# A change to a kernel

A Trainium2 kernel in raw Bass. Each change is traced through the code before it is run; then its result is given, and at the end why.

## The inputs

From the reference program:

~~~python
D_MODEL = 1024
BATCH = 1
SEQ = 512
DEPTH = 2
GRID_W = 64
CTX_LEN = 256
MIX_W = D_MODEL
DA_HEAD_DIM = 64
DA_W = MIX_W // 2
DA_HEADS = DA_W // (2 * DA_HEAD_DIM)
FN_W = MIX_W - DA_W
FN_GROUPS = 4
FN_GW = FN_W // FN_GROUPS
Q_BLOCK = 128
ROPE_THETA = 10000.0
ROPE_AXIS_DIM = DA_HEAD_DIM // 2
HY_FILTER_EMB = 33
HY_FILTER_HIDDEN = 64
HY_DECAY_TARGET = 1e-2
HY_FAST_DECAY = 0.3
HY_SLOW_DECAY = 1.5
FFN_HIDDEN = ((8 * D_MODEL // 3 + 127) // 128) * 128
N_MOD = 6
LN_EPS = 1e-5
F32 = jnp.float32
N_MIXERS = 2
N_HEADS = 8
HEAD_DIM = D_MODEL // N_HEADS
CHUNK = 64
N_GROUPS = 4
EXPERTS_PER_GROUP = 8
N_EXPERTS = N_GROUPS * EXPERTS_PER_GROUP
TOP_K = 2
D_EXPERT = D_MODEL // 2
MOE_BLOCK = 128
EPS = 1e-6
_drawn_inputs = setup_inputs
def setup_inputs(seed=0):
    out = dict(first_inputs(seed))
    for name, value in second_inputs(seed + 1).items():
        if name != "x":
            out[name + "_2"] = value
    return out
def setup_inputs(seed=0):
    import zlib
    import numpy as np
    out = dict(_drawn_inputs(seed))
    spreads = {}
    factors = {'ffn_conv_b': 3.782,
     'da_lam_q2': 2.94,
     'da_subln_g': 8.0,
     'hy_conv_b': 3.182,
     'hy_f_b1': 3.11,
     'hy_f_freq': 4.501,
     'ctx_2': 3.297,
     'c_ctx_2': 4.459,
     'onorm_a_2': 3.862}
    for name, (base, spread) in spreads.items():
        noise = np.random.default_rng([zlib.crc32(name.encode()), seed]).standard_normal(out[name].shape)
        drawn = base * np.exp(spread * noise) if base else spread * noise
        out[name] = jnp.asarray(drawn.astype(out[name].dtype))
    for name, factor in factors.items():
        out[name] = (out[name] * factor).astype(out[name].dtype)
    return out
~~~

## The kernel

This version passes the check below. Parts that the changes do not touch are left out, as marked.

~~~python
import math
from contextlib import ExitStack
import numpy as np
import concourse.bass as bass
from concourse import mybir
F32 = mybir.dt.float32
F32R = mybir.dt.float32r
I32 = mybir.dt.int32
U32 = mybir.dt.uint32
ALU = mybir.AluOpType
ACT = mybir.ActivationFunctionType
AX = mybir.AxisListType
ds = bass.ds
P = 128
# ... lines 15 to 17 left out
TC = 256
# ... lines 19 to 27 left out
NTA = NT + NTC
KEYS = TC + T
# ... lines 30 to 32 left out
BLOCKS = 2 * T // P + EXPERTS
# ... lines 34 to 58 left out
def _const_layout():
    at = 0
    for name, n in (("ident", P), ("ones", P), ("one_over_d", P), ("one_over_p", P), ("swap", P),
                    ("cum_f", P), ("cum_b", P), ("before", P), ("eps", 8),
# ... lines 63 to 67 left out
def _constants():
# ... lines 69 to 73 left out
    put("ident", j == i)
# ... lines 75 to 78 left out
    put("cum_f", j <= i)
    put("cum_b", j >= i)
# ... lines 81 to 106 left out
    pair = np.stack([np.cos(ph.T), np.sin(ph.T)])[:, :, 0:T // 2].reshape(2, 2, P, 2, T // 2)
    pair = pair.transpose(2, 0, 3, 1, 4).reshape(P, -1)
# ... lines 109 to 117 left out
    out = {"const": c, "masks": masks, "rope": rope, "fm_cs": cs, "fm_l": fl, "hy_fwd": fwd, "hy_pair": pair,
           "hy_back": back, "hy_z": z, "hy_decay": decay}
    return {k: np.ascontiguousarray(v, dtype=np.float32) for k, v in out.items()}
class Core:
# ... lines 122 to 128 left out
        self.ps = stack.enter_context(nc.psum_tensor("psum", [P, 8, 512], F32))
# ... lines 130 to 145 left out
    def sem(self, name):
        return self.stack.enter_context(self.nc.semaphore(name))
# ... lines 148 to 151 left out
    def view(self, at, *dims):
        n = int(np.prod(dims))
        v = self.columns(at, n)
        if len(dims) == 1:
            return v
        names = "abcde"[:len(dims)]
        return v.rearrange(f"p ({' '.join(names)}) -> p {' '.join(names)}", **dict(zip(names[:-1], dims[:-1])))
    def rounded(self, v):
        return bass.AP(tensor=self.typed[v.tensor.name], offset=v.offset, ap=v.ap)
    def score(self, half):
        return self.ps.rearrange("p b n -> p (b n)")[:, 1024 * half:1024 * half + KEYS]
    def pair(self, bank, n):
        return self.ps.rearrange("p b n -> p (b n)")[:, 512 * bank:512 * bank + n]
    def const(self, name):
        a, n = _CONST_COLS[name]
        return self.columns(CONST0 + a, n)
# ... lines 168 to 188 left out
    def load_slab(self, sp, n):
        if n >= SLOTS:
            sp.wait_ge(self.slab_out[n % SLOTS], n // SLOTS)
        for (off, dims), src in self.slabs[n][0]:
            sp.dma_start(self.view(RING0 + (n % SLOTS) * SLOT + off, *dims), src)\
# ... lines 194 to 210 left out
class Stage:
# ... lines 212 to 217 left out
    def sync(self, sp): pass
# ... lines 219 to 224 left out
    def wait(self, act):
        act.wait_ge(self.loaded, self.base + 16)
class Modulation(Stage):
    def __init__(self, core, layer, w, bias, cond, cond_ctx, acc=None, slabs=(0, 12)):
# ... lines 229 to 240 left out
        self.turned, self.turned0 = core.shared("mod_turned", self.before(self.slabs))
# ... lines 242 to 269 left out
    def tensor_slab(self, pe, s):
# ... lines 271 to 273 left out
        for i, (_, col) in enumerate(self.jobs[s]):
            pe.wait_ge(self.summed, self.base + q + i + 1 - ahead)
            for j in range(4):
                ins = pe.matmul(c.ps[:, 7, col + j:col + j + 1], self.own(s, i)[:, P * j:P * j + P],
                                c.const("ones")[:, 0:1], start=True, stop=True)
# ... lines 279 to 313 left out
def spread(dve, root, few):
    return dve.transpose(root, few.unsqueeze(2).to_broadcast([P, few.shape[1], 32]))
class Norm(Stage):
    def __init__(self, core, src, dst, tokens, centre, scale, shift, scratch=None, after=None):
# ... lines 318 to 321 left out
        self.after, self.next, self.beside = after, None, None
# ... lines 323 to 345 left out
    def mean_tile(self, pe, k):
        self.wait_tile(pe, k)
        ins = pe.matmul(self.c.ps[:, 0, 0:self.t], self.c.const("one_over_d"), self.src[:, k, :],
# ... lines 349 to 351 left out
    def var_tile(self, pe, k):
        pe.wait_ge(self.act, self.act0 + k + 1)
        ins = pe.matmul(self.c.ps[:, self.bank, 0:self.t], self.c.const("one_over_d"),
# ... lines 355 to 409 left out
    def scalar(self, act):
# ... lines 411 to 425 left out
        for k in range(KD):
            act.wait_ge(self.dve, self.dve_inv + k + 1)
            v = self.dst[:, k, :]
            if self.shift is None:
                ins = act.activation(v, v, ACT.Copy, scale=self.scale(k))
# ... lines 431 to 440 left out
def high(c, act, out, v):
    return act.activation(c.rounded(out), v, ACT.Copy)
# ... lines 443 to 446 left out
        ins = pe.matmul(out, c.rounded(w), c.rounded(x), start=(start and i == 0), stop=(stop and i == 2))
# ... lines 448 to 560 left out
A_V = A_K + HEADS * KEYS
# ... lines 562 to 566 left out
A_PT = A_P + 2 * KEYS
# ... lines 568 to 572 left out
class Opening(Stage):
# ... lines 574 to 585 left out
        self.centred, self.turned, self.normed_c = (0, KD), (2 * KD + 1, 2 * KD + 2), 2 * KD + 2
# ... lines 587 to 595 left out
    def mean(self, pe, i):
        n = (T, TC)[i]
        for k in range(KD):
            if i == 0 and k % 2 == 0:
                pe.wait_ge(self.x_in[k // 2], 16)
            ins = pe.matmul(self.c.ps[:, 2 * i, 0:n], self.c.const("one_over_d"), self.src[i][:, k, :],
                            start=(k == 0), stop=(k == KD - 1))
        ins.then_inc(self.summed, 1)
    def variance(self, pe, i):
        n = (T, TC)[i]
        for k in range(KD):
            pe.wait_ge(self.act, self.squared[i] + k + 1)
            ins = pe.matmul(self.c.ps[:, 2 * i + 1, 0:n], self.c.const("one_over_d"), self.squares[i][:, k, :],
                            start=(k == 0), stop=(k == KD - 1))
        ins.then_inc(self.summed, 1)
    def sync(self, sp):
        c, d = self.c, self.c.d
        x = d["x_t"].rearrange("(k p) t -> p k t", p=P)
        for i in range(4):
            sp.dma_start(c.x[:, 2 * i:2 * i + 2, :], x[:, 2 * i:2 * i + 2, :]).then_inc(self.x_in[i], 16)
        sp.dma_start(c.hc, d["ctx_t"].rearrange("(k p) t -> p k t", p=P)).then_inc(self.hc_in, 16)
# ... lines 617 to 628 left out
    def scalar(self, act):
        c, d = self.c, self.c.d
        act.dma_start(c.view(CONST0, NCONST), d["const"]).then_inc(self.const_in, 16)
# ... lines 632 to 690 left out
class AttentionIn(Stage):
# ... lines 692 to 723 left out
    def tensor(self, pe):
        c = self.c
        def swap(r):
            pe.wait_ge(self.rope_in, r + 1)
            pe.matmul(c.ps[:, 4 + r % 2, :], c.const("swap"), c.view(A_RAW + 512 * (r % 2), T),
# ... lines 729 to 779 left out
    def vector(self, dve):
# ... lines 781 to 783 left out
        def rotate(r):
            m = r % 4
            dst = c.view(A_Q + T * m, T) if r < 4 else c.view(A_K + KEYS * m + TC, T)
# ... lines 787 to 792 left out
        for i, (kind, m) in enumerate(self.tiles):
# ... lines 794 to 800 left out
            elif kind == "kc":
                dve.tensor_copy(c.view(A_K + KEYS * m, TC), ps[:, 0:TC]).then_inc(self.free, 1)
# ... lines 803 to 813 left out
class Attention(Stage):
# ... lines 815 to 835 left out
    def e(self, i, half):
        return self.c.view((A_P, A_P2)[i % 2] + KEYS * half, KEYS)
    def score(self, i, half):
        at = 2 * KEYS * (i % 2) + KEYS * half
        return self.c.ps.rearrange("p b n -> p (b n)")[:, at:at + KEYS]
    def score_pair(self, pe, i, half, wide):
# ... lines 842 to 844 left out
        k = c.view(A_K + KEYS * h, KEYS)[64 * half:64 * half + 64, :]
        cols = ((slice(512, KEYS), slice(0, 512)), (slice(0, KEYS - 512), slice(KEYS - 512, KEYS)))[half][wide]
# ... lines 847 to 864 left out
    def keep_out(self, act, i):
        act.wait_ge(self.out, i + 1)
        act.activation(self.raw[:, i, :], self.c.ps[:, 7, 256:256 + P], ACT.Copy).then_inc(self.kept, 1)
        act.wait_ge(self.kept, i + 1)
        act.activation(self.c.view(A_TMP, P), self.raw[:, i, :], ACT.Square, accum_out=self.ms[:, i:i + 1])
    def exponentials(self, act, i):
# ... lines 871 to 873 left out
        for half in range(2):
            act.activation(self.e(i, half), self.score(i, half), ACT.Exp, bias=self.nms[:, i % 2, half:half + 1],
# ... lines 876 to 895 left out
    def tensor(self, pe):
        c = self.c
        pe.wait_ge(self.lam_prod, 1)
        pe.matmul(c.ps[:, 7, 0:2], c.const("ones")[0:64, :], self.lamp[0:64, :], start=True, stop=True)\
# ... lines 900 to 905 left out
        for i in range(self.TILES):
# ... lines 907 to 913 left out
            for kt in range(NTA):
                if kt == 4 and i:
                    pe.wait_ge(self.kept, i)
                ins = pe.transpose(c.ps[:, 6 + kt // 4, P * (kt % 4):P * (kt % 4) + P],
                                   self.e(i, 0)[:, P * kt:P * kt + P], c.const("ident"))
            ins.then_inc(self.turned, 1)
        self.weigh_values(pe, self.TILES - 1)
    def scalar(self, act):
# ... lines 922 to 925 left out
        act.activation(self.lame, c.ps[:, 7, 0:2], ACT.Exp).then_inc(self.lam_exp, 1)
        self.exponentials(act, 0)
        pt = c.view(A_PT, NTA, T)
        for i in range(self.TILES):
# ... lines 930 to 936 left out
            act.activation(pt[:, 0:4, cols], c.ps[:, 6, :].rearrange("p (k n) -> p k n", k=4), ACT.Copy)
            act.activation(pt[:, 4:6, cols], c.ps[:, 7, 0:256].rearrange("p (k n) -> p k n", k=2), ACT.Copy)
# ... lines 939 to 966 left out
    def turn(self, pe):
        for h in range(HEADS):
            pe.wait_ge(self.scaled, h + 1)
            for t in range(NT):
                ins = pe.transpose(self.c.ps[:, h, P * t:P * t + P], self.raw[:, NT * h + t, :], self.c.const("ident"))
# ... lines 972 to 1188 left out
class HyenaFilter(Stage):
# ... lines 1190 to 1209 left out
        core.hy_norm = core.view(ADA0 + 256 - 16, KD)
# ... lines 1211 to 1300 left out
    def tensor(self, pe):
# ... lines 1302 to 1326 left out
        for m in range(KD):
            ins = pe.matmul(c.ps[:, 7, m:m + 1], self.total[:, P * m:P * m + P], c.const("ones")[:, 0:1],
# ... lines 1329 to 1409 left out
class HyenaConv(Stage):
# ... lines 1411 to 1416 left out
        (self.turned, self.turned_out, self.spec, self.prod, self.y, self.y_out) = (
            core.sem("hyc_" + n) for n in ("turned", "turned_out", "spec", "prod", "y", "y_out"))
# ... lines 1419 to 1424 left out
        core.mix = self.x0
    def tensor(self, pe):
        c = self.c
        for i in range(8):
# ... lines 1429 to 1431 left out
            for m in range(4):
                ins = pe.transpose(c.ps[:, i % 4, P * m:P * m + P], self.v[:, 4 * half + m, P * t:P * t + P],
                                   c.const("ident"))
# ... lines 1435 to 1509 left out
class ShortConv(Stage):
# ... lines 1511 to 1545 left out
    def vector(self, dve):
        c = self.c
        rows = T // GRID_W
        for j in range(2, UNITS):
            self.parts.make_low(dve, j, self.unit(j))
        for j in range(24):
# ... lines 1552 to 1557 left out
            if j < 8:
                dve.tensor_copy(u, ps).then_inc(self.free, 1)
                continue
            dve.drain()
            if j >= 16:
                dve.tensor_tensor(y, y, ps, ALU.mult).then_inc(self.free, 1)
                continue
# ... lines 1565 to 1581 left out
G_GATE = G_MASK + MASKS
G_G, G_BETA, G_GC = G_GATE, G_GATE + 96, G_GATE + 192
# ... lines 1584 to 1586 left out
G_QSQ = G_KZ + KEYS
# ... lines 1588 to 1590 left out
G_V = G_K + KEYS
G_KT = G_V + KEYS
G_VT = G_KT + KEYS
G_COL = G_VT + KEYS
# ... lines 1595 to 1598 left out
COMPACT = NTA * HALF
L_T, L_A, L_L, L_X, L_TTC = (COMPACT * i for i in range(5))
L_TT, L_KBG, L_M = (5 * COMPACT + KEYS * i for i in range(3))
L_QD = L_M + KEYS
L_QK = L_QD + T
# ... lines 1604 to 1607 left out
class DeltaGates:
    def __init__(self, core):
        self.c = core
        self.n = core.slab(k_slab(core.d["w_in_a_2"][0], 4 * D, 4 * D + 32))
        self.rows, self.rows0 = core.shared("table_in", 64)
        (self.full, self.sigmoid, self.shifted, self.soft, self.gate, self.turned) = (
            core.sem("gate_" + n) for n in ("full", "sigmoid", "shifted", "soft", "gate", "turned"))
        self.rowed, self.rowed0 = core.shared("route_rowed", 1)
        v = core.view
        self.g, self.beta, self.gcum = v(G_G, NTA, 16), v(G_BETA, NTA, 16), v(G_GC, NTA, 16)
        self.t1, self.t2 = v(G_T1, NTA, 16), v(G_T2, NTA, 16)
        self.alog, self.dt = v(G_ROW, 16), v(G_ROW + 16, 16)
        self.kept = v(G_LANE + LANE, KEYS)
# ... lines 1621 to 1631 left out
    def keep_rows(self, dve):
        dve.wait_ge(self.full, 2 * KD)
        dve.tensor_copy(self.kept[0:32, :], self.c.pair(0, KEYS)[0:32, :]).then_inc(self.rowed, 1)
    def turn(self, pe):
        c = self.c
        pe.wait_ge(self.rowed, self.rowed0 + 1)
        for t in range(NTA):
            at = T + P * t if t < NTC else P * (t - NTC)
            ins = pe.transpose(c.ps[:, 2, 32 * t:32 * t + 32], self.kept[0:32, at:at + P], c.const("ident")[0:32, 0:32])
        ins.then_inc(self.turned, 1)
    def row(self, v):
        return v.unsqueeze(1).to_broadcast([P, NTA, 16])
    def shift(self, dve):
        dve.wait_ge(self.rows, self.rows0 + 48)
        dve.wait_ge(self.turned, 1)
        dve.tensor_tensor(self.t1, self.ba[:, :, 16:32], self.row(self.dt), ALU.add).then_inc(self.shifted, 1)
    def rates(self, act):
        act.wait_ge(self.rows, self.rows0 + 48)
        act.activation(self.alog, self.alog, ACT.Exp)
# ... lines 1651 to 1653 left out
        act.activation(self.t2, self.t2, ACT.Exp, scale=-1.0)
# ... lines 1655 to 1664 left out
    def sum(self, pe):
        pe.wait_ge(self.gate, 1)
        pe.matmul(self.c.ps[:, 3, 0:96], self.c.const("cum_f"), self.c.view(G_G, 96), start=True, stop=True)
        pe.matmul(self.c.ps[:, 3, 96:192], self.c.const("cum_b"), self.c.view(G_G, 96), start=True, stop=True)\
# ... lines 1669 to 1675 left out
class DeltaIn(Stage):
    def __init__(self, core, layer, context, gates, heads):
        super().__init__(core)
        self.layer, self.context, self.gates, self.heads = layer, context, gates, heads
# ... lines 1680 to 1688 left out
    def tensor(self, pe):
        c = self.c
        for i in range(2):
            for k in range(KD):
                pe.wait_ge(self.squared, self.squared0 + KD * i + k + 1)
                ins = pe.matmul(c.ps[:, 2 + i, 0:(T, TC)[i]], c.const("one_over_d"), self.square(k, i == 1),
                                start=(k == 0), stop=(k == KD - 1))
            ins.then_inc(self.summed, 1)
        c.arrived(pe, self.gates.n)
        for k in range(KD):
            pe.wait_ge(self.tiles, self.tiles0 + k + 1)
            self.gates.tile(pe, k, False)
        self.heads.project(pe, 0, 0, range(KD))
        for k in range(KD):
            pe.wait_ge(self.tiles, self.tiles0 + KD + k + 1)
            self.gates.tile(pe, k, True)
        c.used(pe.drain(), self.gates.n)
    def scalar(self, act):
        c, heads = self.c, self.heads
        self.gates.fetch(act)
# ... lines 1709 to 1732 left out
    def vector(self, dve):
        c, heads, full = self.c, self.heads, self.gates.full
# ... lines 1735 to 1753 left out
        self.gates.keep_rows(dve)
class DeltaHeads(Stage):
    PER = {"slab": 64, "full": 6, "centre": 5, "conv": 5, "silu": 6, "coef": 1, "nk": 1, "rows": 32,
           "osq": 1, "ofull": 1, "oturn": 1, "ostd": 1, "weighed": 1, "mixed": 1, "values_out": 1, "keys_out": 1, "qk": 1,
           "tri": 2, "cross": 2, "side": 1, "scored": 1, "a": 12, "a_in": 10, "a_out": 14, "x": 12,
           "upd": 12, "z": 10, "r": 10, "vn": 12, "vn_out": 13, "vnd": 10, "su": 10, "s": 10, "o": 1,
           "begun": 4, "grew": 5, "osum": 1}
    COUNTED = {"gram": ("begun", (1,)), "qkp": ("begun", (2,)), "turned": ("begun", (3, 4)),
               "flat": ("grew", (1, 3)), "grown": ("grew", (2, 4)), "eg": ("grew", (5,))}
    def __init__(self, core, gates):
        super().__init__(core)
        self.gates = gates
# ... lines 1766 to 1768 left out
        self.cols = core.sem("dn_cols")
        v = core.view
        self.q, self.k, self.v = v(G_Q, T), v(G_K, KEYS), v(G_V, KEYS)
        self.kt, self.vt = v(G_KT, NTA, P), v(G_VT, NTA, P)
        self.g_all, self.beta_all, self.gcum_all = (v(at, NTA, 2, DHEADS) for at in (G_G, G_BETA, G_GC))
# ... lines 1774 to 1777 left out
        self.kz, self.q_sq, self.qk = v(G_KZ, KEYS), v(G_QSQ, T), v(G_QK, T)
        self.order = [[0, 1, 2, 3, 4, 5], [1, 0, 5, 4, 3, 2]]
        self.o, self.o_sq = v(G_O, T), v(G_OSQ, T)
        core.mix = v(G_MIX, KD, T)
        self.before = len(core.slabs)
# ... lines 1783 to 1806 left out
            if h == 0:
                self.weights_low(pool, 0)
            self.halve_decays(pool, h)
            self.pool_head(pool, h)
            if h + 1 < DHEADS:
                self.weights_low(pool, h + 1)
        self.add_q(pool, DHEADS - 1)
        self.weigh_o(pool, DHEADS - 1)
    def halve_decays(self, pool, h):
        for l in range(2):
            m = self.lane(l, L_M, NTA, P)
            tri = self.c.const(("cum_f", "cum_b")[l]).unsqueeze(1).to_broadcast([P, NTA, P])
            self.wait(pool, h, "flat", l + 1)
            pool.tensor_tensor(m, m, tri, ALU.mult).then_inc(self.s["tri"], 1)
    def pool_head(self, pool, h):
        if h:
            self.add_q(pool, h - 1)
            self.wait(pool, h - 1, "o", 1)
            self.wait(pool, h - 1, "s", 10)
        self.wait(pool, h, "grown", 2)
        for l in range(2):
            end = P - 1 if l == 0 else 0
# ... lines 1829 to 1834 stand in the diff
        for l in range(2):
            pool.tensor_tensor(self.lane(l, L_QK, T), self.qk, self.lane(l, L_M, KEYS)[:, TC:KEYS], ALU.mult)
        pool.drain().then_inc(self.s["scored"], 1)
        if h:
            self.weigh_o(pool, h - 1)
    def add_q(self, pool, h):
        self.wait(pool, h, "osq", 1)
        pool.tensor_tensor(self.o_sq, self.o_sq, self.q_sq, ALU.add).then_inc(self.s["ofull"], 1)
    def weigh_o(self, pool, h):
        self.wait(pool, h, "vn_out", 13)
        pool.tensor_tensor(self.mixed(h), self.mixed(h), self.o, ALU.mult).then_inc(self.s["weighed"], 1)
    def corner(self, l):
        first, second = self.halves()
        return (second, first) if l == 0 else (first, second)
    def halves(self):
        return (slice(0, HALF), slice(HALF, P))
    def lane(self, l, at, *dims):
        return self.c.view(G_LANE + LANE * l + at, *dims)
    def compact(self, l, at):
        return self.lane(l, at, NTA, HALF)
    def mixed(self, h):
        return self.c.view(G_MIX + h * T, T)
    def mask(self, v, l):
        return self.c.view(G_MASK + HALF * ((WHOLE + 1) * l + v), HALF).unsqueeze(1).to_broadcast([P, NTA, HALF])
    def ident(self):
        return self.c.view(G_MASK + MASKS - HALF, HALF).unsqueeze(1).to_broadcast([P, NTA, HALF])
# ... lines 1861 to 1865 left out
        return self.inverse_bank(l).rearrange("p (t n) -> p t n", n=HALF)
    def st(self, l, i):
        return self.c.view(G_S + P * (4 * l + i), P)
    def wait(self, eng, h, name, n):
        if name in self.COUNTED:
            name, counts = self.COUNTED[name]
            n = counts[n - 1]
        eng.wait_ge(self.s[name], h * self.PER[name] + n)
    TILES = [(1, False), (1, True), (0, False), (2, True), (2, False), (3, False)]
    PARTS = (1, 0, 2, 3)
    def slab_dst(self):
        return self.c.view(RING0 + SLOT * (self.before % SLOTS), 4, KD, P)
    def sync(self, sp):
        c = self.c
        w = c.d["w_in_a_2"][0]
        slot = self.before % SLOTS
        if self.before >= SLOTS:
            sp.wait_ge(c.slab_out[slot], self.before // SLOTS)
        for h in range(DHEADS):
            if h:
                self.wait(sp, h - 1, "full", 6)
            for part in range(4):
# ... lines 1888 to 1897 stand in the diff
        self.wait(sp, DHEADS - 1, "full", 6)
    def tensor(self, pe):
        c = self.c
        self.project(pe, 0, 1, range(KD))
        self.gates.turn(pe)
        for i in range(2, 5):
            self.project(pe, 0, i, range(KD))
# ... lines 1905 to 1911 stand in the diff
            self.tensor_invert(pe, h)
            self.tensor_scan(pe, h)
        self.tensor_sums(pe, DHEADS - 1)
    def vector(self, dve):
        self.convolve(dve, 0, 0)
        self.gates.shift(dve)
        for i in range(1, 3):
            self.convolve(dve, 0, i)
        self.gates.decay(dve)
        for i in range(3, 5):
            self.convolve(dve, 0, i)
        self.gates.keep_sums(dve)
        dve.drain().then_inc(self.cols, 1)
        for l in range(2):
            rows, cols = self.corner(l)
            dve.memset(self.lane(l, L_TT, NTA, P)[rows, :, cols], 0.0)
        self.column_scales(dve, 0)
        for l in range(2):
            self.weigh(dve, 0, l)
            self.scale_columns(dve, 0, l)
        for l in range(2):
            self.open_inverse(dve, 0, l)
# ... lines 1934 to 1939 left out
    def scalar(self, act):
# ... lines 1941 to 1945 left out
        self.gates.rates(act)
# ... lines 1947 to 1956 left out
        self.keep_scores(act, 0)
        for h in range(DHEADS):
            self.scalar_invert(act, h)
            self.scalar_scan(act, h)
        self.square_o(act, DHEADS - 1)
        self.deviate_o(act, DHEADS - 1)
    def project(self, pe, h, i, ks):
        c = self.c
        part, ctx = self.TILES[i]
        x_high, x, n = self.src[ctx]
        if ks[0] == 0:
            pe.wait_ge(self.low, 4 * h + (self.low0 + self.PARTS.index(part) + 1))
            if i >= 2:
                self.wait(pe, h, "conv", i - 1)
            elif i == 0 and h:
                self.wait(pe, h - 1, "values_out", 1)
            elif i == 1 and h > 1:
                self.wait(pe, h - 2, "mixed", 1)
        for k in ks:
            if h == 0 and i < 2:
                pe.wait_ge(self.cut, self.cut0 + (KD if ctx else 0) + k + 1)
            ins = three(c, pe, c.ps[:, 4 + i % 2, 0:n], self.slab_high[:, part, k, :], self.slab_dst()[:, part, k, :],
# ... lines 1979 to 1989 stand in the diff
        ins.then_inc(self.s["begun"], 1)
# ... lines 1991 to 1996 stand in the diff
        ins.then_inc(self.s["begun"], 1)
    def turn_values(self, pe, h):
        self.wait(pe, h, "silu", 6)
        for t in range(NTA):
            ins = pe.transpose(self.c.pair(4, KEYS)[:, P * t:P * t + P], self.v[:, P * t:P * t + P], self.c.const("ident"))
        ins.then_inc(self.s["begun"], 1)
    def turn_keys(self, pe, h):
        self.wait(pe, h, "cross", 2)
        for t in range(NTA):
            ins = pe.transpose(self.c.pair(6, KEYS)[:, P * t:P * t + P], self.k[:, P * t:P * t + P], self.c.const("ident"))
        ins.then_inc(self.s["begun"], 1)
    def tensor_sums(self, pe, h):
        c = self.c
        self.wait(pe, h, "ofull", 1)
        pe.matmul(c.ps[:, 5, :], c.const("one_over_p"), self.o_sq, start=True, stop=True).then_inc(self.s["osum"], 1)
    def tensor_invert(self, pe, h):
        c, s = self.c, self.s
        def place(l):
            self.wait(pe, h, "upd", l + 1)
            if l == 0:
                self.wait(pe, h, "qk", 1)
            elif h:
                self.wait(pe, h - 1, "vn_out", 13)
            for half in self.halves():
                pe.matmul(self.inverse_bank(l)[half], c.const("ident")[half, half], self.lane(l, L_TTC, COMPACT)[half],
                          start=True, stop=True, skip_group_check=True)
        def masked(v, l):
# ... lines 2024 to 2031 left out
            for t in range(NTA):
                if v > WHOLE:
                    ins = pe.matmul(out[rows, t, :], self.compact(l, L_X)[cols, t, :], T_[cols, t, :], start=True, stop=True)
                    continue
# ... lines 2036 to 2038 left out
        def update(v, l):
            TT, A, whole = self.compact(l, L_TTC), self.compact(l, L_A), self.lane(l, L_TT, NTA, P)
# ... lines 2041 to 2048 left out
            for t in range(NTA):
                if v > WHOLE:
                    ins = pe.matmul(at[cols, t, :], A[rows, t, :], whole[rows, t, rows], start=True, stop=True)
                    continue
# ... lines 2053 to 2073 left out
    def tensor_scan(self, pe, h):
        c, s = self.c, self.s
        more = h + 1 < DHEADS
        for step in range(NTA):
# ... lines 2078 to 2088 left out
            for l in range(2):
# ... lines 2090 to 2098 left out
                pe.matmul(c.ps[:, 2 * l, P:2 * P], self.lane(l, L_TT, NTA, P)[:, t, :], r, start=True, stop=True)\
# ... lines 2100 to 2104 left out
            for l in range(2):
                i = 2 * step + l
                t = self.order[l][step]
                if i == 2 * NTC:
                    self.wait(pe, h, "scored", 1)
                if t >= NTC:
                    out = c.ps[:, 1, P * (t - NTC):P * (t - NTC) + P]
                    cols = slice(P * (t - NTC), P * (t - NTC) + P)
                    pe.matmul(out, self.st(l, 0), self.lane(l, L_QD, T)[:, cols], start=(i == 2 * NTC), stop=False,
                              skip_group_check=True)
                self.wait(pe, h, "vn_out", i + 1)
                if t >= NTC:
                    pe.matmul(out, self.st(l, 2), self.lane(l, L_QK, T)[:, cols], start=False, stop=True,
# ... lines 2118 to 2126 left out
                if step == 4:
                    self.scores(pe, h + 1)
        pe.drain().then_inc(s["o"], 1)
    def dest(self, i):
        return (self.k[:, TC:KEYS], self.k[:, 0:TC], self.q, self.v[:, 0:TC], self.v[:, TC:KEYS])[i]
    def tap(self, h, tap, part):
        return self.taps[:, tap, part, h:h + 1]
    def centre(self, act, h, i):
        part, ctx = self.TILES[i]
        self.wait(act, h, "full", i + 1)
        act.activation(self.dest(i), self.c.ps[:, 4 + i % 2, 0:TC if ctx else T], ACT.Copy, scale=self.tap(h, 1, part))\
            .then_inc(self.s["centre"], 1)
    def silu(self, act, h, i):
        self.wait(act, h, "conv", i + 1)
        act.activation(self.dest(i), self.dest(i), ACT.Silu).then_inc(self.s["silu"], 1)
    def gate(self, act, h):
        self.wait(act, h, "full", 6)
        act.activation(self.mixed(h), self.c.ps[:, 5, :], ACT.Silu).then_inc(self.s["silu"], 1)
    def convolve(self, dve, h, i):
        part, ctx = self.TILES[i]
        self.wait(dve, h, "centre", i + 1)
        conv3(dve, self.dest(i), self.c.ps[:, 4 + i % 2, :], self.tap(h, 0, part), self.tap(h, 2, part), TC if ctx else T)\
# ... lines 2149 to 2168 stand in the diff
        self.wait(act, h, "qkp", 1)
        if h:
            self.wait(act, h - 1, "scored", 1)
        act.activation(self.qk, self.c.ps[:, 3, :], ACT.Copy).then_inc(self.s["qk"], 1)
    def key_norms(self, act, h):
        self.wait(act, h, "coef", 1)
        act.activation(self.nk, self.sums, ACT.Sqrt).then_inc(self.s["nk"], 1)
    def keep_values(self, act, h):
        self.wait(act, h, "turned", 1)
        self.wait(act, h, "nk", 1)
        for t in range(NTA):
            ins = act.activation(self.vt[:, t, :], self.c.pair(4, KEYS)[:, P * t:P * t + P], ACT.Copy,
                                 scale=self.nk[:, t:t + 1])
        ins.then_inc(self.s["values_out"], 1)
    def keep_keys(self, act, h):
        self.wait(act, h, "turned", 2)
        act.activation(self.kt.rearrange("p t n -> p (t n)"), self.c.pair(6, KEYS), ACT.Copy).then_inc(self.s["keys_out"], 1)
    def square_q(self, act):
        act.activation(self.q_sq, self.q, ACT.Square, scale=P * math.sqrt(RMS_EPS))
    def keep_o(self, act, h):
        self.wait(act, h, "o", 1)
        act.activation(self.o, self.c.ps[:, 1, :], ACT.Copy).then_inc(self.s["vn_out"], 1)
# ... lines 2191 to 2199 left out
    def scalar_invert(self, act, h):
        c, s = self.c, self.s
        def keep_update(v, l):
            whole = self.lane(l, L_TT, NTA, P)
            rows, cols = self.corner(l)
            if v < WHOLE:
                self.wait(act, h, "upd", 2 * v + 1 + l)
                ins = act.activation(self.compact(l, L_TTC), self.inverse_sum(l), ACT.Copy)
            elif v == WHOLE:
                self.wait(act, h, "x", 2 * v - 1 + l)
                for half in (cols, rows):
                    ins = act.activation(whole[half, :, half], self.inverse_sum(l)[half], ACT.Copy)
            else:
                self.wait(act, h, "x", 2 * v - 1 + l)
                ins = act.activation(whole[cols, :, rows], self.product(l)[cols], ACT.Copy)
            ins.then_inc(s["a_out"], 1)
        def keep_corner(l):
            rows = self.corner(l)[0]
            self.wait(act, h, "a", 11 + l)
            act.activation(self.compact(l, L_A)[rows], self.product(l)[rows], ACT.Copy).then_inc(s["a_out"], 1)
# ... lines 2220 to 2239 left out
    def scalar_scan(self, act, h):
        c, s = self.c, self.s
        for i in range(2 * NTA):
# ... lines 2243 to 2246 left out
            act.activation(self.st(l, 2), c.ps[:, 2 * l, P:2 * P], ACT.Copy, scale=self.coef[:, l, t:t + 1])\
                .then_inc(s["vn_out"], 1)
            if h + 1 < DHEADS and l:
                if step:
                    self.centre(act, h + 1, step - 1)
                if step == 0:
                    self.wait(act, h, "scored", 1)
# ... lines 2254 to 2266 left out
    def column_scales(self, dve, h):
        self.wait(dve, h, "gram", 1)
        g, diagonal = self.c.pair(6, KEYS).rearrange("p (t n) -> p t n", n=P), self.compact(0, L_L)
        for half in self.halves():
            dve.tensor_tensor(diagonal[half], g[half, :, half], self.ident()[half], ALU.mult)
# ... lines 2272 to 2278 left out
        dve.tensor_tensor(self.ahead, self.beta_all[:, :, :, h].rearrange("p t l -> p l t"),
                          self.inverse.unsqueeze(1).to_broadcast([P, 2, NTA]), ALU.mult)
        dve.drain().then_inc(self.s["coef"], 1)
    def weigh(self, dve, h, l):
        m, g = self.lane(l, L_M, NTA, P), self.c.pair(6, KEYS).rearrange("p (t n) -> p t n", n=P)
# ... lines 2284 to 2288 left out
    def scale_columns(self, dve, h, l):
        L_ = self.compact(l, L_L)
        dve.tensor_tensor(L_, L_, self.ahead[:, l, :].unsqueeze(2).to_broadcast([P, NTA, HALF]), ALU.mult)
        dve.drain()
    def open_inverse(self, dve, h, l):
# ... lines 2294 to 2296 left out
        dve.tensor_tensor(TT, TT, self.ident(), ALU.add)
        dve.drain()
        dve.transpose(self.lane(l, L_T, COMPACT), self.lane(l, L_TTC, COMPACT))
        dve.drain().then_inc(self.s["upd"], 1)
    def cross(self, dve, h, l):
        m, g = self.lane(l, L_M, NTA, P), self.c.pair(6, KEYS).rearrange("p (t n) -> p t n", n=P)
        rows, cols = self.corner(l)
        X = self.compact(l, L_X)[cols]
        scale = self.ahead[:, l, :].unsqueeze(2).to_broadcast([P, NTA, HALF])
# ... lines 2306 to 2309 left out
    def scan_columns(self, dve, h):
        for l in range(2):
            end = P - 1 if l == 0 else 0
            dve.tensor_copy(self.kd[:, l, :], self.lane(l, L_M, NTA, P)[:, :, end])
# ... lines 2314 to 2330 left out
    def vector_invert(self, dve, h):
# ... lines 2332 to 2335 left out
        def turn(v, l):
            self.wait(dve, h, "x", 2 * v - 1 + l)
            if v < WHOLE:
                ins = dve.transpose(self.lane(l, L_T, COMPACT), self.inverse_bank(l))
# ... lines 2340 to 2359 left out
    def vector_scan(self, dve, h):
        c, s = self.c, self.s
        more = h + 1 < DHEADS
        for step in range(NTA):
# ... lines 2364 to 2374 left out
            for l in range(2):
                i = 2 * step + l
                t = self.order[l][step]
                if step == NTA - 1:
                    continue
# ... lines 2380 to 2384 left out
            for l in range(2):
                i = 2 * step + l
                t = self.order[l][step]
                if step == NTA - 1:
                    continue
# ... lines 2390 to 2423 left out
class Route(Stage):
    def __init__(self, core, i, norm):
# ... lines 2426 to 2451 left out
        self.pairs, self.lane = self.floats[:, P + BLOCKS + 4:counts - 1], self.floats[:, counts - 1:counts]
# ... lines 2453 to 2461 left out
    def keep_rows(self, act, i):
        act.wait_ge(self.turned, self.base["turned"] + i + 1)
        rows = self.ht[:, i // 2, :].rearrange("p (k h q) -> p h k q", k=KD, h=2)[:, i % 2]
        act.activation(rows, self.c.ps[:, i % 4, :].rearrange("p (q k) -> p k q", k=KD), ACT.Copy)\
            .then_inc(self.turned_out, 1)
    def scalar(self, act):
        c = self.c
        act.wait_ge(self.logits, self.base["logits"] + 1)
        act.activation(self.lg_rows[64:100, :], c.ps[64:100, 6, :], ACT.Copy).then_inc(self.rowed, 1)
        act.wait_ge(self.sub, self.base["sub"] + 1)
        act.activation(self.eg, self.eg, ACT.Exp).then_inc(self.exp, 1)
# ... lines 2473 to 2475 left out
        act.activation(self.e2, self.e2, ACT.Exp).then_inc(self.exp, 1)
# ... lines 2477 to 2497 left out
    def tensor(self, pe):
# ... lines 2499 to 2506 left out
        for t in range(NT):
            for at in (0, 64):
                ins = pe.transpose(c.ps[:, 7 - at // 32, 36 * t:36 * t + 36], self.lg_rows[at:at + 36, P * t:P * t + P],
                                   c.const("ident")[at:at + 36, at:at + 36])
        ins.then_inc(self.logits, 1)
        for i in range(8):
# ... lines 2513 to 2515 left out
            for m in range(4):
                ins = pe.transpose(c.ps[:, i % 4, P * m:P * m + P], c.h[:, 4 * half + m, P * t:P * t + P], c.const("ident"))
            ins.then_inc(self.turned, 1)
        pe.wait_ge(self.hot_done, self.base["hot_done"] + 1)
        pe.matmul(c.ps[:, 5, 0:32 * (NT + 1)], c.const("ones"), self.sums.rearrange("p t e -> p (t e)"),
                  start=True, stop=False, skip_group_check=True)
        ins = pe.matmul(c.ps[:, 5, 0:32 * NT], c.const("before"), self.both.rearrange("p t e -> p (t e)"),
# ... lines 2523 to 2525 left out
        pe.matmul(c.ps[0:1, 6, 0:P], self.first_of, c.const("ident"), start=True, stop=True).then_inc(self.listed, 1)
# ... lines 2527 to 2531 left out
    def vector(self, dve):
        c, new = self.c, self.new
        iota = c.const("iota")
        def row(v, n, m):
            return v.unsqueeze(1).to_broadcast([P, n, m])
        def col(v, m):
            return v.unsqueeze(2).to_broadcast([P, v.shape[1], m])
# ... lines 2539 to 2594 left out
        dve.tensor_scalar(same, evens, self.lane, None, ALU.is_equal)
        dve.tensor_scalar(half, self.lane, 0.5, None, ALU.mult)
        ts(half_up, self.lane, 0.5, 0.5, ALU.mult, ALU.add)
# ... lines 2598 to 2610 left out
        for kind in range(2):
            dve.tensor_tensor_scan(ends[:, kind], c.const("ones")[:, 0:EXPERTS], blocks[:, kind], 0.0, ALU.mult, ALU.add)
# ... lines 2613 to 2616 left out
        scaled(neg_light, half_up, heavies, self.lane, ALU.min, ALU.subtract)
# ... lines 2618 to 2676 left out
        none, second, pair = new(BLOCKS + 2), new(BLOCKS + 2), new(BLOCKS + 2)
# ... lines 2678 to 2682 left out
        scaled(pair, slots, -1.0, none, ALU.add, ALU.add)
        dve.tensor_tensor(idx[:, :, 0], pair, second, ALU.subtract)
        dve.tensor_copy(idx[:, :, 1], pair)
# ... lines 2686 to 2688 left out
class Experts(Stage):
# ... lines 2690 to 2724 left out
    def sync(self, sp):
        sp.wait_ge(self.route.planned, self.route.base["planned"] + 1)
        first, more = self.steps(sp)
        def load(step, i, o, j, fresh=False, after=None):
            e = sp.value_load(self.plan[0:1, ds(2 * step + o, 1)], min_val=0, max_val=EXPERTS - 1)
            s = 3 * (o % 2) + j
            if not fresh:
                if j < 2:
                    sp.wait_ge(self.hidden, 4 * i + (2 * o + j + 1))
                else:
                    sp.wait_ge(self.result, 2 * i + (o + 1))
            if after:
                sp.wait_ge(after, 16 * i + 16)
            src = (self.w1, self.w3, self.w2)[j][ds(e, 1)].rearrange("a (p k) n -> p (a k) n", p=P)
            sp.dma_start(self.slot(s, *((KD, 512) if j < 2 else (4, D))), src).then_inc(self.w_in[s], 16)
        load(0, first, 0, 0, True)
        load(0, first, 0, 1, True)
        sp.wait_ge(self.c.stage_end, 4 * self.number)
# ... lines 2743 to 2748 left out
        with sp.Fori(0, more - 1) as step:
# ... lines 2750 to 2820 left out
    def tensor(self, pe):
        c = self.c
        ident = c.const("ident")
# ... lines 2824 to 2828 left out
        def turn(i, o):
            b = o % 2
            pe.wait_ge(self.gather[b], 16 * i + (16 * (o // 2) + 16))
            for half in range(2):
                for k in range(4):
                    ins = pe.transpose(c.ps[:, half, P * k:P * k + P],
                                       self.g[:, b, P * (4 * half + k):P * (4 * half + k + 1)], ident)
# ... lines 2836 to 2875 left out
        def turn_hidden(i, o):
            pe.wait_ge(self.prod, 2 * i + (o + 2))
            for k in range(4):
                ins = pe.transpose(c.ps[:, 4, P * k:P * k + P], self.hh[:, P * k:P * k + P], ident)
# ... lines 2880 to 2915 left out
    def scalar(self, act):
# ... lines 2917 to 2919 left out
        def gt(i, o):
            act.wait_ge(self.turned, 4 * i + (2 * o + 1))
            act.activation(self.gt_sb[:, 0:4, :].rearrange("p k n -> p (k n)"), c.ps[:, 0, :], ACT.Copy).then_inc(self.gt, 1)
# ... lines 2923 to 2931 left out
        def ht(i, o):
            act.wait_ge(self.hturned, 2 * i + (o + 1))
            act.activation(self.ht_sb.rearrange("p k n -> p (k n)"), c.ps[:, 4, :], ACT.Copy).then_inc(self.ht, 1)
        def y_heavy(i, o):
            act.wait_ge(self.result, 2 * i + (o + 3))
            self.wait_sent(act, i, o)
            act.activation(self.y_sb[:, o % 2, 512:D], c.ps[:, 6, :], ACT.Copy).then_inc(self.y_out, 1)
        def y_light(i, o):
            act.wait_ge(self.result, 2 * i + (o + 3))
            self.wait_sent(act, i, o)
            act.activation(self.y_sb[0:64, o % 2, 512:D], c.ps[64:P, 5, :], ACT.Copy).then_inc(self.y_out, 1)
# ... lines 2943 to 3031 left out
class Combine(Stage):
# ... lines 3033 to 3036 left out
        self.rows = [core.shared(f"combine_rows{t}", 16) for t in range(NT)]
        self.sum, self.sum0 = core.shared("combine_sum", NT)
        self.turned, self.turned0 = core.shared("combine_turned", KD)
        self.y = core.view(W0, NT, 2, D)
    def scalar(self, act):
        rows = self.c.d["pair_rows"].rearrange("(k t p) n -> p t k n", k=2, t=NT)
# ... lines 3043 to 3060 left out
    def tensor(self, pe):
        c = self.c
        for t in range(NT):
            pe.wait_ge(self.sum, self.sum0 + t + 1)
            for m in range(KD):
                ins = pe.transpose(c.ps[:, m, P * t:P * t + P], self.y[:, t, 0, P * m:P * m + P], c.const("ident"))
                if t == NT - 1:
                    ins.then_inc(self.turned, 1)
class Store(Stage):
# ... lines 3070 to 3073 left out
    def sync(self, sp):
        out = self.c.d["out"].rearrange("(k p) t -> p k t", p=P)
        for k in range(KD):
            sp.wait_ge(self.norm.tiles, self.norm.tiles0 + k + 1)
            sp.dma_start(out[:, k, :], self.c.h[:, k, :]).then_inc(self.stored, 16)
        sp.wait_ge(self.stored, self.base + 16 * KD)
def stages(core):
# ... lines 3081 to 3120 left out
    for i in range(2):
        l = 2 + i
        if i == 0:
# ... lines 3124 to 3126 left out
            gates = DeltaGates(c)
            heads = DeltaHeads(c, gates)
            add(DeltaIn(c, l, ffn.ahead, gates, heads), joined=True)
# ... lines 3130 to 3149 left out
def build(nc, d):
    with ExitStack() as stack:
        core = Core(nc, d, stack)
# ... lines 3153 to 3159 left out
        def _(sp):
            n = 0
            plan[0].sync(sp)
            for s in plan:
                if isinstance(s, DeltaHeads):
                    while n < s.before:
                        core.load_slab(sp, n)
                        n += 1
                    s.sync(sp)
                if isinstance(s, Experts):
                    while n < s.at:
                        core.load_slab(sp, n)
                        n += 1
                    s.sync(sp)
                    sp.wait_ge(core.stage_end, 4 * (s.number + 1))
                    combine = plan[s.index + 1]
                    for t in range(NT):
                        combine.wait_rows(sp, t)
            while n < len(core.slabs):
                core.load_slab(sp, n)
                n += 1
            plan[-1].sync(sp)
# ... lines 3182 to 3222 left out
    rows = np.concatenate([vec[n].reshape(k, P) for n, k in _VECTORS])
# ... lines 3224 to 3247 left out
~~~

## The check

Each version is built for the chip and then run in the instruction-level simulator with its race detector on. The run must end, and the outputs must be finite and agree with the reference within bounds. A version can fail by a data race, a semaphore race, a deadlock, NaN or inf, wrong values, a read of memory that it has not written, or a refusal by the build. The simulator fills memory that was never written with NaN and refuses most reads of bytes that still belong to an earlier tile.

## Change 1, to the kernel above

~~~diff
--- before.py
+++ after.py
@@ -1829,6 +1829,8 @@
             pool.tensor_copy(self.gl[:, l, :], self.lane(l, L_KBG, NTA, P)[:, :, end])
         pool.tensor_copy(self.kz, self.k)
         pool.drain().then_inc(self.s["side"], 1)
+        if h == 0:
+            pool.wait_ge(self.gates.rows, self.gates.rows0 + 64)
         for l in range(2):
             pool.tensor_tensor(self.lane(l, L_QD, T), self.q, self.lane(l, L_KBG, KEYS)[:, TC:KEYS], ALU.mult)
         self.wait(pool, h, "qk", 1)
@@ -1888,10 +1890,10 @@
                 at = h * P + D * part
                 sp.dma_start(self.slab_dst()[:, part], w[:, at:at + P].rearrange("(k p) n -> p k n", p=P))\
                     .then_inc(self.s["slab"], 16)
-            if h:
-                self.wait(sp, h - 1, "scored", 1)
-            else:
+            if h == 0:
                 sp.wait_ge(self.gates.rows, self.gates.rows0 + 64)
+                continue
+            self.wait(sp, h - 1, "scored", 1)
             for l in range(2):
                 rows = self.table.rearrange("(t l) (b n) -> l b t n", l=2, n=P)[l, h]
                 sp.dma_start(self.lane(l, L_KBG, NTA, P), rows.partition_broadcast(P)).then_inc(self.s["rows"], 16)
@@ -1905,7 +1907,9 @@
         self.gates.sum(pe)
         self.project(pe, 0, 5, range(KD))
         pe.wait_ge(self.cols, 1)
-        pe.transpose(c.ps[0:96, 6, 0:P], c.view(G_GC, 96), c.const("ident")).then_inc(self.gates.turned, 1)
+        pe.transpose(c.ps[0:96, 3, 0:P], c.view(G_GC, 96), c.const("ident")).then_inc(self.gates.turned, 1)
+        self.first_decays(pe, 0)
+        self.first_decays(pe, 1)
         self.gram(pe, 0)
         self.scores(pe, 0)
         for h in range(DHEADS):
@@ -1979,11 +1983,19 @@
                         x_high[:, k, :], x[:, k, :], k == 0, k == KD - 1)
         if ks[-1] == KD - 1:
             ins.then_inc(self.s["full"], 1)
+    def first_decays(self, pe, l):
+        c = self.c
+        if l:
+            self.wait(pe, 0, "grown", 1)
+        for t in range(NTA):
+            ins = pe.matmul(c.pair(6, KEYS)[:, P * t:P * t + P], self.g_all[:, t, l, 0:1].to_broadcast([P, P]),
+                            c.const(("cum_f", "cum_b")[l]), start=True, stop=True)
+        ins.then_inc(self.gates.turned, 1)
     def gram(self, pe, h):
         c = self.c
         self.wait(pe, h, "silu", 2)
         if h == 0:
-            pe.wait_ge(self.cols, 2)
+            self.wait(pe, 0, "grown", 2)
         for t in range(NTA):
             cols = slice(P * t, P * t + P)
             ins = pe.matmul(c.pair(6, KEYS)[:, cols], self.k[:, cols], self.k[:, cols], start=True, stop=True)
@@ -1991,6 +2003,8 @@
     def scores(self, pe, h):
         c = self.c
         self.wait(pe, h, "silu", 3)
+        if h == 0:
+            pe.wait_ge(self.cols, 2)
         for t in range(NTC, NTA):
             ins = pe.matmul(c.ps[:, 3, P * (t - NTC):P * (t - NTC) + P], self.k[:, P * t:P * t + P],
                             self.q[:, P * (t - NTC):P * (t - NTC) + P], start=True, stop=True)
@@ -2149,20 +2163,24 @@
             .then_inc(self.s["conv"], 1)
     def keep_table(self, act):
         act.wait_ge(self.gates.turned, 3)
-        staged = self.lane(0, L_KBG, P)[0:96, :]
-        act.activation(staged, self.c.ps[0:96, 6, 0:P], ACT.Copy).then_inc(self.cols, 1)
+        staged = self.lane(0, L_QD, P)[0:96, :]
+        act.activation(staged, self.c.ps[0:96, 3, 0:P], ACT.Copy).then_inc(self.cols, 1)
         act.wait_ge(self.cols, 2)
         act.dma_start(self.table.rearrange("a (b n) -> (a b) n", n=P), staged).then_inc(self.gates.rows, 16)
     def decay(self, act, h, l):
         c, s = self.c, self.s
         m, rows = self.lane(l, L_M, NTA, P), self.lane(l, L_KBG, NTA, P)
-        self.wait(act, h, "rows", 32)
+        if h:
+            self.wait(act, h - 1, "rows", 32)
+        else:
+            act.wait_ge(self.gates.turned, 4 + l)
+            rows = c.pair(6, KEYS).rearrange("p (t n) -> p t n", n=P)
         for t in range(NTA):
             act.activation(m[:, t, :], rows[:, t, :], ACT.Relu, scale=-1.0, bias=self.gcum_all[:, t, l, h:h + 1])
         act.drain()
         flat = self.lane(l, L_M, KEYS)
         act.activation(flat, flat, ACT.Exp, scale=-1.0).then_inc(s["grew"], 1)
-        act.activation(rows, rows, ACT.Exp).then_inc(s["grew"], 1)
+        act.activation(self.lane(l, L_KBG, NTA, P), rows, ACT.Exp).then_inc(s["grew"], 1)
     def growth(self, act, h):
         act.activation(self.eg, self.gcum_all[:, :, :, h].rearrange("p t l -> p l t"), ACT.Exp).then_inc(self.s["grew"], 1)
     def keep_scores(self, act, h):
~~~

### Trace

1. The diff, hunk by hunk.
 - `pool_head`: at h == 0 Pool waits for `gates.rows` at rows0+64 before it writes `L_QD`.
 - `sync`: head 0 keeps the wait on `gates.rows` and then continues. The two broadcast DMAs into `L_KBG` remain for heads 1 and up.
 - `tensor`: the transpose of `G_GC` moves from bank 6 to bank 3, and two `first_decays` calls follow.
 - `first_decays` (new): six matmuls per lane into `pair(6, KEYS)`, with one increment of `gates.turned`. `gram` at h == 0 waits for "grown" 2 instead of `cols` 2.
 - `scores` at h == 0 waits for `cols` 2.
 - `keep_table`: staged in lane 0 `L_QD`, read from bank 3. `decay`: head 0 reads PSUM, later heads wait for "rows" of h-1, and Exp writes `L_KBG`.

2. Do the matmuls give the same numbers as the table? The Trainium skill's TensorE page says a matmul is `lhsT.T @ rhs`. Here lhsT[k,i] = g[k,t,l,0] and rhs[k,j] = cum_f[k,j], so out[i,j] = sum over k of g[k]·cum_f[k,j]. `gates.sum` uses `cum_f` as lhsT and g as rhs, so gcum[j] is that same sum. Lane 1 uses `cum_b` likewise. The removed path put table row (t, l, head 0), position n, on every partition: rows[p,t,n] = gcum[n,t,l,0]. Identical in layout. Rounding between the two sums may differ slightly; Relu then Exp(-x) turns that into a relative error near fp32 rounding.

3. Operand legality. `g_all[:, t, l, 0:1]` is [P,1], and its broadcast has step 0 along the free dimension with dim 0 still the partitions. Each output is 128 columns: t = 0..3 fills columns 0..511 of bank 6, t = 4, 5 fills 0..255 of bank 7. No tile crosses a bank, and each has `start=True, stop=True`, so clearing the bank's bits harms no open sum. ScalarE reads 768 contiguous PSUM columns over two banks, as `keep_keys` does too, and writes SBUF. All of it is legal.

4. Who wrote g before the read? `g` and `g_all` are both G_G with 96 columns. `gates.sum` waits for `gate` 1 before reading it, earlier on the same PE queue. No printed line rewrites G_G afterwards; `keep_sums` is left out, though its name and inputs point at G_GC.

5. Bank 3. The gate sums occupy columns 0:192. DVE reads them in `keep_sums`, followed by `dve.drain().then_inc(self.cols, 1)`. PE has `pe.wait_ge(self.cols, 1)` before the transpose, so the overwrite is ordered. ACT reads columns 0:P after `turned` 3 and raises `cols` to 2. Does `scores(0)` overwrite too early? The added `pe.wait_ge(self.cols, 2)` is exactly that fence. `gram` lost this wait, but no longer shares a bank with the staged transpose.

6. `gates.turned`: `turn` gives 1, the transpose must reach 3 because `keep_table` waits for 3 (the `sum` increment sits in an omitted continuation), then `first_decays(0)` gives 4 and `first_decays(1)` gives 5. `decay` waits for 4 + l: 4 and 5. All increments come from PE, whose matmuls complete in program order by the TensorE page, so no wait can be met by a wrong increment.

7. Banks 6 and 7 handover. Lane 0 is written, then `turned` is 4. ACT does six Relu reads, a drain, Exp of flat (`grew` 1), Exp of rows (`grew` 2). `first_decays(1)` waits for "grown" 1, which COUNTED maps to `grew` 2. Lane 1 follows: `grew` 3 and 4. `gram(0)` waits for "grown" 2 = `grew` 4, so its overwrite comes after ACT's last PSUM read. `growth` brings `grew` to 5; the per-head total of 5 is unchanged.

8. A cycle? PE now holds `gram(0)` until ACT ends both decays. These need `turned` 4 and 5, and `gcum_all`, which DVE wrote before `cols` 1. DVE's `column_scales(0)` waits for gram, but the decays need nothing from DVE after `cols` 1. ACT's order between `gates.rates` and `keep_scores` is left out; the printed waits of `keep_table`, `gate`, `silu`, `square_q` and `growth` depend on nothing past `gram`. `keep_scores(0)`, which needs "qkp", is printed after that block. No cycle in the printed lines.

9. The staging move. ACT writes lane 0 `L_QD` columns 0:128, partitions 0:96, waits `cols` 2, and issues the DMA that adds 16 to `gates.rows`. ACT may then write `L_KBG` while that DMA still reads, hence the move: `L_QD` starts KEYS after `L_M`, so neither decay output touches it. The next writer of `L_QD` is Pool in `pool_head(0)`, now behind rows0+64. The fetch contributes 48 (waited on in `shift` and `rates`) and the DMA 16, so 64 needs every completion, which the DMA page makes the sign that data has moved. Closed.

10. Rows counts. With head 0's DMAs gone, head 1's bring `rows` to 32 and head 7's to 224. `wait(act, h - 1, "rows", 32)` asks for 32(h-1)+32 = 32h: 32 at h = 1, 128 at h = 4, 224 at h = 7. Equal every time. `continue` skips only the `scored` wait and the row loop, as the next printed line is the final `full` wait. Head 1's table read in DRAM is still behind SP's rows0+64.

11. `L_KBG` and `L_M` at head 0. ACT writes all 768 columns of both before `grew` 2 and 4; Pool reads after `flat` and `grown` 2. The SP overwrite for head 1 waits for `scored` of head 0, after Pool's reads and drain. Lane 1's `kept` covers columns 0..767, below `L_KBG` at 5·COMPACT + KEYS.

12. Weighing. The riskiest new access is reuse of banks 6 and 7 by lane 1 and then `gram`, and it is closed by the "grown" 1 and 2 waits; the staged DMA source is closed by Pool's wait for rows0+64. What remains open is only ACT's omitted order and unseen users of `L_QD`. The forecast is a pass.

Verdict before the run: it passes the check (chance of passing: 87 in 100).

### Result

The version passed the check. It also gave the right result on a Trainium2 chip.

## Why change 1 passed

A near version failed with a data race:

~~~text
RaceCondition: Single-core race (core 0)
WRITE(work) without proper synchronization with prior op READ(work) that updates table_in to 128, but this WRITE only waited on table_in >= 112. The prior op is SDMA packets on HWDGE queue of Activation (qActDynamicHW) engines 0,1,2,3,4,5,6,7,8,9,10,11,12,13,14,15 (#32 on engine 0).
Prior Instruction I-16495 : ACT DMACopy wait:S[dn_cols]>=2 out=[dt.float32@h_rows_set:[[128, 96], [1, 128]]] in=[dt.float32@work_set+13152:[[24334, 96], [1, 128]]] queue=qActDynamicHW mode=Copy oob_is_err=True cce_op=AluOpType.bypass single_packet=False ant_dge_precooked=True  update:S[table_in]+=16
[cut]
~~~

From that version to this one:

~~~diff
--- before.py
+++ after.py
@@ -1830,4 +1830,6 @@
         pool.tensor_copy(self.kz, self.k)
         pool.drain().then_inc(self.s["side"], 1)
+        if h == 0:
+            pool.wait_ge(self.gates.rows, self.gates.rows0 + 64)
         for l in range(2):
             pool.tensor_tensor(self.lane(l, L_QD, T), self.q, self.lane(l, L_KBG, KEYS)[:, TC:KEYS], ALU.mult)
~~~

It holds because Pool waits for the staged table's DMA before overwriting its source. `keep_table` now puts the table in lane 0 `L_QD` (128 columns, partitions 0:96) and issues `act.dma_start(...)`, adding 16 to `gates.rows`. Pool's first `L_QD` write for head 0 falls in those bytes. Its `grown` 2 wait covers ACT's activations, not that DMA's source read.

The line that closes it is `pool.wait_ge(self.gates.rows, self.gates.rows0 + 64)`. The near version differs only by lacking it and its guard.

The message names that DMA (96 partitions, 128 columns, after `S[dn_cols]>=2`), which brings `table_in` to 128, while the write waited only for 112. With rows0 = 64 those are rows0+64 and rows0+48, the latter being what `shift` and `rates` wait for. The write's instruction is cut; likely Pool's lane 0 `L_QD` product.

SP's own wait at rows0+64 does not order Pool's head 0 write of `L_QD`. Before the change the table was staged in `L_KBG`, which SP overwrote after that wait.

The deciding rule is in the DMA page of the Trainium skill: only the full completion count shows all data landed. The message applies it. On a chip the near version was not run.

The trace in hindsight. Step 9 decided it: it found Pool to be the next writer of `L_QD` and closed it with rows0+64, counted as 48 + 16 = 64. Step 12 is false in "What remains open is only ACT's omitted order and unseen users": step 4 also rested on the left-out `keep_sums`, step 6 on the omitted continuation of `sum`, and earlier users of banks 6 and 7 were left out and not traced before `first_decays(0)`. The pass settles these doubts for the check, and the correct chip run shows no harm there in that run. Step 10's counts recompute: 32, 128 and 224 at heads 1, 4 and 7.

To carry over. When a change moves a DMA's staging source to another buffer, find that buffer's next writer and check that its own engine waits, directly or through others, for the DMA's full completion count. A wait on a different queue, or for the compute that came after the DMA's issue, is not enough.
